# A change to a kernel

A Trainium2 kernel in raw Bass. Each change is traced through the code before it is run; then its result is given, and at the end why.

## The inputs

From the reference program:

~~~python
D_MODEL = 1024
BATCH = 1
SEQ = 256
DEPTH = 2
CHUNK = 64
MEM_LEN = 256
HEAD_GROUP = 64
A_WIDTH = 384
B_WIDTH = 320
C_WIDTH = 320
MIX_WIDTH = A_WIDTH + B_WIDTH + C_WIDTH
N_MIX_GROUPS = MIX_WIDTH // HEAD_GROUP
C_GROUPS = C_WIDTH // HEAD_GROUP
A_KERNEL = 31
B_KERNEL = 3
GMLP_BLOCK = 128
PROJ_WIDTH = 2 * A_WIDTH + 3 * B_WIDTH + 2 * C_WIDTH
X_HEADS = 4
X_HEAD_DIM = D_MODEL // X_HEADS
D_FF = 2816
N_EXPERTS = 8
TOP_K = 2
D_EXPERT = 3584
N_DENSE = (DEPTH + 1) // 2
N_MOE = DEPTH // 2
EPS = 1e-6
DEPTH_2 = 1
MLSTM_HEADS = 4
MLSTM_HEAD_DIM = 256
MLSTM_WIDTH = MLSTM_HEADS * MLSTM_HEAD_DIM
MLSTM_CHUNK = 128
N_GATE_COLS = 4 * MLSTM_HEADS
LRU_WIDTH = D_MODEL
LRU_BLOCKS = 8
LRU_BLOCK_DIM = LRU_WIDTH // LRU_BLOCKS
LRU_C = 8.0
CONV_WIDTH = 4
CONV_PAD = (2, 1)
PEER_HEADS = 8
PEER_N_KEYS = 128
PEER_N_EXPERTS = PEER_N_KEYS * PEER_N_KEYS
PEER_QUERY_DIM = 256
PEER_HALF = PEER_QUERY_DIM // 2
PEER_TOPK = 16
PEER_TOKEN_BLOCK = 128
_drawn_inputs = setup_inputs
def setup_inputs(seed=0):
    out = dict(first_inputs(seed))
    for name, value in second_inputs(seed + 1).items():
        if name != "x":
            out[name + "_2"] = value
    return out
def setup_inputs(seed=0):
    import zlib
    import numpy as np
    out = dict(_drawn_inputs(seed))
    spreads = {}
    factors = {'norm_x_g': 4.779,
     'mlstm_norm_g_2': 13.619,
     'lru_b_r_2': 122.231,
     'lru_b_i_2': 22.607,
     'final_norm_g_2': 22.434,
     'norm2_g_2': 11.514,
     'lru_conv_b_2': 2.976}
    for name, (base, spread) in spreads.items():
        noise = np.random.default_rng([zlib.crc32(name.encode()), seed]).standard_normal(out[name].shape)
        drawn = base * np.exp(spread * noise) if base else spread * noise
        out[name] = __import__('jax').numpy.asarray(drawn.astype(out[name].dtype))
    for name, factor in factors.items():
        out[name] = (out[name] * factor).astype(out[name].dtype)
    return out
~~~

## The kernel

This version passes the check below. Parts that the changes do not touch are left out, as marked.

~~~python
from contextlib import ExitStack
import concourse.bass as bass
from concourse import mybir
from concourse.alu_op_type import AluOpType as ALU
ACT = mybir.ActivationFunctionType
AX = mybir.AxisListType
F32 = mybir.dt.float32
I32 = mybir.dt.int32
F32R = mybir.dt.float32r
U32 = mybir.dt.uint32
P = 128
EPS = 1e-6
DEPTH, D, SEQ = 2, 1024, 256
KT, TB = D // P, SEQ // P
A_W, BC_W = 384, 320
A_TAPS, B_TAPS, C_TAPS = 31, 3, 4
HEADS, HD = 4, 256
FF, N_EXP, EXP_W = 2816, 8, 3584
# ... lines 19 to 35 left out
BATCH_SLOTS = [(PAIR_ROWS * n, PAIR_ROWS) for n in range(TB * BLOCK_BATCHES - 1)] + [(TB * SLOTS - 2, 1), (TB * SLOTS - 1, 1)]
# ... lines 37 to 39 left out
def row_buffers():
    order, rotation = [], [i for i in range(ROW_BUFS) if i not in BUF_JOINS]
    for c in range(TB * SLOTS):
        for i, first in BUF_JOINS.items():
            if c == first:
# ... lines 45 to 58 left out
GATE_UP, DOWN = 4 * CHUNKS, ET // 2
EXP_TILES = GATE_UP + DOWN
FFN_GATE_UP, FFN_DOWN = FT, FT // 2
FFN_TILES = FFN_GATE_UP + FFN_DOWN
# ... lines 63 to 69 stand in the diff
    def __init__(self, pe, banks, group_done, took_sems, loads):
        self.pe, self.banks, self.group_done, self.took_sems = pe, banks, group_done, took_sems
        self.total, self.given = 0, {"v": 0, "a": 0}
        self.after, self.took, self.open = {}, {}, []
# ... lines 74 to 77 left out
    def begin(self, who, key):
# ... lines 79 to 83 left out
        self.took[key] = n + 1
        self.open.append(key)
        return self.banks[who][n % 4]
    def end(self, mm, key=None):
        key = key or self.open[0]
        self.open.remove(key)
        self.total += 1
        self.after[key] = self.total
# ... lines 92 to 104 left out
    def split_tile(self, size, split, dmas=1):
# ... lines 106 to 108 left out
        self.pe.wait_ge(split, j + 1)
# ... lines 110 to 121 left out
        self.given["a"] += EXP_A * (turns - 1)
class Experts:
    def __init__(self, groups, sem, name):
# ... lines 125 to 130 stand in the diff
    def __init__(self, eng, sem):
        self.eng, self.sem, self.n, self.turn, self.per = eng, sem, 0, None, 0
    def value(self, n):
        return n if self.turn is None else n + self.turn * self.per
    def then(self, ins):
        ins.then_inc(self.sem, 1)
        self.n += 1
    def settle(self, back=0):
        if self.n > back:
            self.eng.wait_ge(self.sem, self.value(self.n - back))
    def now(self, ins):
        self.then(ins)
        self.settle()
# ... lines 144 to 149 left out
def two_blocks(nc, t, out):
    with ExitStack() as ctx:
        def sb(name, shape, dt=F32):
            return ctx.enter_context(nc.sbuf_tensor(name, shape, dt))
        def sem(name):
            return ctx.enter_context(nc.semaphore(name))
# ... lines 156 to 167 left out
        squares = sb("squares", [P, KT, SEQ])
        ident = sb("ident", [P, P])
# ... lines 170 to 173 left out
        iota = sb("iota", [P, P])
        gate_bias = sb("gmlp_bias", [P, DEPTH, 3, P])
        spatialT = sb("spatialT", [P, DEPTH, 5, P])
        cols = sb("cols", [P, 474])
        mean_row = sb("neg_mean", [P, SEQ])
        std_row = sb("std", [P, SEQ])
        rstd_row = sb("rstd", [P, SEQ])
        eps = sb("eps", [P, 1])
        router = sb("router", [P, KT, N_EXP])
        small = sb("small", [P, 256])
# ... lines 184 to 187 left out
        def view(off, *shape, extra=False):
            n = 1
            for s in shape:
                n *= s
            assert off + n <= (EXTRA if extra else WORK), (off, shape)
            flat = dense[:, EXTRA_AT + off:EXTRA_AT + off + n] if extra else work[:, off:off + n]
            if len(shape) == 1:
                return flat
            names = "abcd"[:len(shape)]
            kw = {c: s for c, s in zip(names, shape)}
            return flat.rearrange(f"p ({' '.join(names)}) -> p {' '.join(names)}", **kw)
        psum_all = ctx.enter_context(nc.psum_tensor("banks", [P, 8, 512], F32))
        psum = [psum_all[:, i, :] for i in range(8)]
        banks = {"v": psum[0:4], "a": psum[4:8]}
        def pair(bank, n=2, w=SEQ):
# ... lines 203 to 234 left out
        mem_g, kF, vM = view(0, KT, SEQ, extra=True), view(2048, KT, SEQ, extra=True), view(4096, TB, D, extra=True)
        qF = view(2048, KT, SEQ)
        probs = view(8192, HEADS, TB, SEQ)
        probsT = squares[:, :, :].rearrange("p (h m) s -> p h m s", h=HEADS)
        oF = view(0, KT, SEQ)
        def raw_tile(j):
            return raw_tiles[:, j % RING, :]
        def low_tile(j):
            return low_tiles[:, j % RING, :]
        def high_tile(j):
            return high_tiles[:, j % RING, :]
# ... lines 246 to 250 left out
        y_low, o_low = by_k(work_parts[:, Y_AT:Y_AT + KT * SEQ]), by_k(work_parts[:, HID_AT:HID_AT + KT * SEQ])
        attended_high = by_k(work_parts[:, O_HIGH_AT:O_HIGH_AT + KT * SEQ])
        h_gained = view(3 * TILE_F + X_HIGH_AT, KT, SEQ, extra=True)
# ... lines 254 to 271 stand in the diff
        top_raw = small[:, 160:176].bitcast(U32).rearrange("p (b e) -> p b e", b=TB)
        xm_pad = view(0, KT, SEQ + C_TAPS - 1)
        xm_conv = view(2072, KT, SEQ)
        qM, kM = view(4120, KT, SEQ), view(6168, KT, SEQ)
        vL = view(8216, TB, D)
# ... lines 277 to 281 left out
        gate_cols = squares[:, 0, :].rearrange("p (b g r) -> p b g r", b=TB, g=2)
        g_in, g_fo, g_t, g_z, g_w, g_q, g_b, g_a = (squares[0:64, i, :] for i in range(8))
        g_max, g_sum, g_zero, g_one = g_t, g_z, g_w, mean_row[0:64, :]
        a_cols = small[:, 96:224].rearrange("p (b r) -> p b r", b=TB)
        gate_row = small[:, 240:256]
        hM = view(2072, KT, SEQ)
        o_sig = view(0, KT, SEQ, extra=True)
        gain_sq, both_gains = view(0, KT, P), small[:, 224:232]
# ... lines 290 to 296 left out
        lru_t = squares
# ... lines 298 to 324 left out
        final_ss, final_std, final_rstd = (small[:, 32 + 2 * i:34 + 2 * i] for i in range(3))
        row_std, row_rstd = small[:, 40:42], small[:, 42:44]
# ... lines 327 to 330 left out
        dve_step, act_step, pool_step = sem("dve_step"), sem("act_step"), sem("pool_step")
# ... lines 332 to 352 left out
        out_done = sem("out_stored")
        routing_ready = sem("routing_ready")
# ... lines 355 to 362 stand in the diff
        a_ready = sem("gate_rows_ready")
        sel_ready = sem("head_sel_ready")
# ... lines 365 to 397 left out
        EPS_AP = eps[:, 0:1]
        G = None
        passes = []
# ... lines 401 to 411 left out
        def _(pe):
            nonlocal G
            G = Groups(pe, banks, group_done, took_sems, loads)
# ... lines 415 to 429 left out
            def norm_sums(key, parts=4):
                arrived = set()
                def square(k):
                    if k // (KT // parts) not in arrived:
                        arrived.add(k // (KT // parts))
                        pe.wait_ge(sq_ready, seen.next("sq"))
                    return squares[:, k, :]
                sum_features("a", key, square)
            def row_sums(key, parts=4):
                bank = G.begin("a", key)
                first = seen.n.get("sq", 0)
                seen.n["sq"] = first + parts
                for k in range(KT):
                    pe.wait_ge(sq_ready, first + k // (KT // parts) + 1)
                    for b in range(TB):
                        mm = pe.matmul(bank[:, b:b + 1], squares[:, k, b * P:(b + 1) * P], ones[:, 0:1],
                                       start=(k == 0 and b == 0), stop=(k == KT - 1 and b == TB - 1))
                G.end(mm)
# ... lines 448 to 484 left out
            def split_group(bank, tile, widths, high_x, low_x):
                high, low = tile
# ... lines 487 to 510 left out
            def mixer(l):
# ... lines 512 to 550 left out
                for p in range(3):
                    n = 2 if p < 2 else 1
                    first = p * P if p < 2 else BC_W - P
# ... lines 554 to 582 left out
            def key_value(l, i):
                high, low = tile = split_tile(KT, 2 * P)
# ... lines 585 to 632 left out
            def feed_forward():
                norm_sums("ffn_ms")
# ... lines 635 to 642 left out
                for i in range(FFN_DOWN):
                    pe.wait_ge(ffn_hid_split, i + 1)
                    high, low = split_tile(2, D)
                    for r in range(2):
                        f = 2 * i + r
                        for c in range(KT):
                            n_ = slice(c * P, (c + 1) * P)
                            mm = parts(down[c // 2][:, (c % 2) * SEQ:(c % 2 + 1) * SEQ], high[:, r, n_], low[:, r, n_],
# ... lines 651 to 657 left out
            def routing():
                x = normed()
                bank = G.begin("v", "logits")
                for k in range(KT):
                    for b in range(TB):
# ... lines 663 to 669 stand in the diff
                pe.matmul(bank[:, N_EXP:2 * N_EXP], ones[:, :], chosen[:, 0, :], start=True, stop=False)
                pe.matmul(bank[:, N_EXP:2 * N_EXP], tri[:, :], chosen[:, 1, :], start=False, stop=True)
                pe.matmul(bank[:, 2 * N_EXP:3 * N_EXP], ones[:, :], chosen[:, 0, :], start=True, stop=False)
                G.end(pe.matmul(bank[:, 2 * N_EXP:3 * N_EXP], ones[:, :], chosen[:, 1, :], start=False, stop=True))
                for b in range(TB):
                    for half in range(2):
# ... lines 676 to 689 stand in the diff
                                mm = pe.transpose(bank[:, (b + 1) * P:(b + 2) * P], weighted_now[:, b, :], ident[:, :])
# ... lines 691 to 698 stand in the diff
                    def taken(who, key):
                        pe.wait_ge(g.took_sems[who], g.took[key] + e * (EXP_V if who == "v" else EXP_A))
                    def split(j, rows_):
                        pe.wait_ge(g.split, e * EXP_TILES + j + 1)
                        return (a.rearrange("p (k n) -> p k n", k=rows_) for a in (high_tile(j), low_tile(j)))
# ... lines 704 to 707 left out
                    def hidden_transposes(c, bank):
                        taken("v", ("up", c))
                        for i in range(4):
                            mm = pe.transpose(bank[:, i * P:(i + 1) * P], he[:, c % 2, i * P:(i + 1) * P], ident[:, :])
                        g.end(mm, ("hidden", c))
                    for c in range(CHUNKS):
                        for n_, (who, name) in enumerate((("a", "gate"), ("v", "up"))):
                            bank = g.begin(who, (name, c))
                            for half in range(2):
                                high, low = split(4 * c + 2 * n_ + half, KT // 2)
                                for i in range(KT // 2):
                                    k = half * (KT // 2) + i
                                    mm = parts(bank, xe_high[:, k, :], xe_low[:, k, :], high[:, i, :], low[:, i, :], k == 0, k == KT - 1)
# ... lines 721 to 728 left out
                    for d in range(DOWN):
                        if d % 2 == 0:
                            pe.wait_ge(g.hidden_split, e * CHUNKS + d // 2 + 1)
                        high, low = split(GATE_UP + d, 2)
                        for i in range(2):
                            f = 2 * d + i
                            for h in range(2):
                                n_ = slice(h * 512, (h + 1) * 512)
                                mm = parts(halves[h], he_high[:, f, :], he_low[:, f, :], high[:, i, n_], low[:, i, n_], f == 0, f == ET - 1)
                                if f == ET - 1:
                                    g.end(mm, ("down", h))
                        if d < DOWN - 1:
                            mark(mm)
# ... lines 742 to 752 stand in the diff
                    for k in range(KT):
                        if k % 2 == 0:
                            bank = g.begin("v", ("scatter", k // 2))
# ... lines 756 to 759 left out
                g.close(N_EXP)
# ... lines 761 to 766 left out
            passes[:] = [G, Groups(pe, banks, more_done, more_took, [])]
            for g, name in zip(passes, ("experts", "more")):
# ... lines 769 to 774 left out
            with pe.If(overflow > 0):
# ... lines 776 to 778 left out
                for who in "va":
                    pe.wait_ge(more_took[who], passes[1].given[who])
# ... lines 781 to 916 left out
            def peer():
# ... lines 918 to 970 left out
                def mix(b, halves, n):
                    pe.wait_ge(diag_ready, n + 1)
                    first, rows_n = BATCH_SLOTS[n]
# ... lines 974 to 1031 left out
        def _(sp):
            n = resume = 0
            def load(*parts):
# ... lines 1035 to 1038 left out
                for place, src in parts:
                    sp.dma_start(place(raw_tiles[:, slot, :]), src).then_inc(loads[slot], 16)
# ... lines 1041 to 1073 left out
            def expert_tiles(g, e, first, last):
                gate, up, down = (t[n_][0].rearrange("e (k p) n -> p (e k) n", p=P) for n_ in ("moe_w_gate", "moe_w_up", "moe_w_down"))
                for j in range(first, last):
# ... lines 1077 to 1082 left out
                    sp.dma_start(raw_tile(j).rearrange("p (k n) -> p k n", k=src.shape[1]), src).then_inc(g.raw_loads[j % RING], 16)
# ... lines 1084 to 1130 left out
        def _(pool):
            step = Steps(pool, pool_step)
            pool.memset(ones[:, :], 1.0).then_inc(ones_ready, 1)
            step.then(pool.memset(ident[:, :], 0.0))
# ... lines 1135 to 1138 left out
            pool.iota(iota[:, :], [[1, P]], base=0, channel_multiplier=0, allow_small_or_imprecise_dtypes=True)
            step.settle()
            pool.affine_select(out=ident[:, :], in_=ident[:, :], compare_op=ALU.not_equal, fill=1.0, base=0,
                               pattern=[[-1, P]], channel_multiplier=1)
            step.now(pool.affine_select(out=tri[:, :], in_=tri[:, :], compare_op=ALU.is_ge, fill=0.0, base=0,
                                        pattern=[[1, P]], channel_multiplier=-1))
            step.now(pool.affine_select(out=lower[:, :], in_=lower[:, :], compare_op=ALU.is_ge, fill=0.0, base=0,
                                        pattern=[[-1, P]], channel_multiplier=1))
# ... lines 1147 to 1157 stand in the diff
            pool.affine_select(out=s, in_=s, compare_op=ALU.not_equal, fill=1.0, base=0,
                               pattern=[[-32, 2], [-1, 4], [0, P]], channel_multiplier=1).then_inc(sel_ready, 1)
            users = {}
            for c in range(TB * SLOTS):
# ... lines 1162 to 1166 left out
                elif G.row_freed[i]:
                    pool.wait_ge(*G.row_freed[i])
                users[i] = c
                pool.indirect_dma_start(out=pair_row(c).rearrange("p t d -> p (t d)"), out_offset=None,
                                        in_=t["peer_rows"], in_offset=bass.IndirectOffsetOnAxis(ap=rows_at[:, c:c + 1], axis=0)
                                        ).then_inc(gathered[i], 16)
        @block.scalar
        def _(act):
# ... lines 1175 to 1186 left out
            def ready(key):
                round_ahead(key)
                act.wait_ge(group_done, G.after[key])
            def take(ins):
                ins.then_inc(act_took, 1)
            params(act)
            def square(src, n=KT):
                act.activation(squares[:, 0:n, :], src, ACT.Square).then_inc(sq_ready, 1)
# ... lines 1195 to 1197 left out
            def banks_of(key):
                return banks["a"][(G.took[key] - 1) % 4]
            def square_parts():
                return [(squares[:, 2 * g:2 * g + 2, :], hF[:, 2 * g:2 * g + 2, :]) for g in range(4)]
            def norm(key, h_key, gain=None):
                for g, (dst, src) in enumerate(square_parts()):
# ... lines 1204 to 1206 left out
                    if gain is not None:
                        for k in (2 * g, 2 * g + 1):
                            act.activation(x_high[:, k, :], hF[:, k, :], ACT.Copy, scale=gain(k)).then_inc(x_rounded, 1)
# ... lines 1210 to 1215 left out
            def load_memory():
                act.dma_start(mem_hat, t["mem"]).then_inc(memory_loaded, 16)
                act.dma_start(spatialT[:, :, :, :], t["gmlp_ws"]).then_inc(memory_loaded, 16)
# ... lines 1219 to 1221 left out
            def mixer(l):
# ... lines 1223 to 1262 left out
                def layer_norm(name, n, src, last64, kv):
# ... lines 1264 to 1266 left out
                    if last64:
                        step.then(act.activation(squares[:, 0:2, :], src[:, 0:2, :], ACT.Square))
                        act.activation(squares[0:64, 2, :], src[0:64, 2, :], ACT.Square).then_inc(sq_ready, 1)
# ... lines 1270 to 1286 left out
                for g in range(4):
                    ready(("group_ms", l, g))
                    take(act.activation(std8[:, 2 * g:2 * g + 2, :], pair(banks_of(("group_ms", l, g))), ACT.Ln,
                                        bias=EPS_AP, scale=1.0 / 64))
                for g in range(4):
                    act.wait_ge(act_took, G.took["group_ms", l, g])
                    s = std8[:, 2 * g:2 * g + 2, :]
                    act.activation(s, s, ACT.Exp, scale=-0.5).then_inc(group_rstd_ready, 1)
# ... lines 1295 to 1304 left out
            def attention(l):
# ... lines 1306 to 1310 left out
                for h in range(HEADS):
                    act.wait_ge(max_ready, HEADS * l + h + 1)
                    bank = banks_of(("scores", l, h))
                    for b in range(TB):
                        c = h * TB + b
                        ins = act.activation(probs[:, h, b, :], bank[:, b * SEQ:(b + 1) * SEQ], ACT.Exp, bias=small[:, c:c + 1],
                                             scale=HD ** -0.5, accum_out=small[:, 8 + c:9 + c])
                    take(ins)
                for h in range(HEADS):
                    ready(("o", l, h))
                    bank = banks["v"][(G.took["o", l, h] - 1) % 4]
                    act.activation(attended_high[:, 2 * h:2 * h + 2, :], pair(bank), ACT.Copy).then_inc(o_rounded, 1)
            def feed_forward():
                norm("ffn_ms", ("xo", 0), lambda k: c_vec(0, FFN_G, k))
                seen.next("xs")
                for c in range(FFN_GATE_UP // 2):
# ... lines 1327 to 1330 left out
                    take(act.activation(sil[:, c % 2, :, :], pair(banks_of(("ffn", 0, c))), ACT.Silu))
            def routing():
# ... lines 1333 to 1337 left out
                g = passes[0]
                act.wait_ge(*G.before_experts)
                def first_rounds(*js):
                    for j in js:
# ... lines 1342 to 1349 stand in the diff
                    for half in range(2):
# ... lines 1351 to 1357 stand in the diff
                    return banks["a"][(g.took[key] - 1) % 4]
                def took_it(ins):
                    ins.then_inc(g.took_sems["a"], 1)
                def round_tile(e, j):
                    wait_used(act, g, e, j)
                    act.wait_ge(g.raw_loads[j % RING], 16 * (j // RING + 1) + e * (16 * EXP_TILES // RING))
                    act.activation(high_tile(j), raw_tile(j), ACT.Copy).then_inc(g.high, 1)
                def expert(e, follow):
# ... lines 1366 to 1375 left out
                    for j in range(EXP_TILES):
                        if j + EXP_AHEAD < EXP_TILES:
                            round_tile(e, j + EXP_AHEAD)
                        elif follow:
                            round_tile(e + 1, j + EXP_AHEAD - EXP_TILES)
                        if j < GATE_UP and j % 4 == 1:
                            gate(j // 4)
                        elif j <= GATE_UP and j >= 8 and j % 4 == 0:
                            hidden(j // 4 - 2)
                        elif j == GATE_UP + 2:
# ... lines 1386 to 1405 left out
            with act.If(overflow > 0):
                experts(1)
                act.wait_ge(more_took["v"], passes[1].given["v"])
            def mlstm():
# ... lines 1410 to 1417 left out
                act.activation(lam_t, lam_t, ACT.Exp, scale=-1.0).then_inc(exp_done, 1)
# ... lines 1419 to 1422 left out
                act.activation(g_t, g_t, ACT.Exp, scale=-1.0).then_inc(exp_done, 1)
# ... lines 1424 to 1459 left out
            def lru_gate(name, d, groups):
                dst, bias = (lru_a, BR) if name == "r" else (lru_u, BI)
                for g in groups:
                    act.wait_ge(group_done, G.after[name, d, g])
                    for i in range(2):
                        k = 2 * g + i
                        ins = act.activation(dst[:, k, :], banks_of((name, d, g))[:, i * SEQ:(i + 1) * SEQ], ACT.Sigmoid,
                                             bias=col(C2 + bias + 8 * d + k))
                    take(ins)
            def lru():
                for d in range(2):
# ... lines 1471 to 1485 left out
                    act.activation(lru_t[:, :, :], lru_t[:, :, :], ACT.Sqrt).then_inc(lru_s_ready, 1)
# ... lines 1487 to 1505 left out
            def peer():
# ... lines 1507 to 1517 left out
                def share(u):
# ... lines 1519 to 1526 left out
                def final(b):
# ... lines 1528 to 1535 left out
                    act.activation(final_std[:, b:b + 1], final_ss[:, 1:2], ACT.Sqrt, bias=final_ss[:, 0:1], scale=1.0 / D).then_inc(final_std_ready, 1)
                def gelu(n):
# ... lines 1538 to 1540 left out
                    act.activation(acts[:, s], dots[:, s], ACT.Gelu, scale=row_rstd[:, b:b + 1]).then_inc(act_ready, 1)
# ... lines 1542 to 1581 left out
        def _(dve):
            seen = Tally()
            step = Steps(dve, dve_step)
            def ready(key):
                dve.wait_ge(group_done, G.after[key])
            def bank_of(key):
                return banks["v"][(G.took[key] - 1) % 4]
            def take(ins):
                ins.then_inc(dve_took, 1)
# ... lines 1591 to 1593 left out
            def norm(key, gain):
                inverse_std(key)
                for k in range(KT):
                    dve.scalar_tensor_tensor(xF[:, k, :], hF[:, k, :], gain(k), rstd_row[:, :], ALU.mult, ALU.mult).then_inc(x_ready, 1)
# ... lines 1598 to 1600 left out
            def low_ahead(key):
                nonlocal lows
                while lows < len(G.splits) and G.splits[lows] < G.tiles_at[key] + AHEAD:
                    j, n, size = lows, G.splits[lows], G.sizes[lows]
                    dve.wait_ge(tiles_rounded, j + 1)
                    dve.tensor_tensor(low_tiles[:, n % RING, 0:size], raw_tiles[:, n % RING, 0:size],
                                      high_tiles[:, j % HIGH_RING, 0:size].bitcast(F32), ALU.subtract).then_inc(tiles_split, 1)
                    lows += 1
            def split_x():
                n = seen.next("xs") - 1
                for k in range(KT):
                    dve.wait_ge(x_rounded, KT * n + k + 1)
                    dve.tensor_tensor(x_low[:, k, :], xF[:, k, :], x_high[:, k, :].bitcast(F32), ALU.subtract).then_inc(x_split, 1)
# ... lines 1614 to 1631 left out
            def gained_low_parts(g):
                n = seen.n["xs"]
                dve.wait_ge(dve_took, G.took[("xo", 0), g])
                for k in (2 * g, 2 * g + 1):
                    dve.wait_ge(x_rounded, KT * n + k + 1)
                    dve.scalar_tensor_tensor(x_low[:, k, :], hF[:, k, :], c_vec(0, FFN_G, k), x_high[:, k, :].bitcast(F32),
                                             ALU.mult, ALU.subtract).then_inc(x_split, 1)
# ... lines 1639 to 1653 left out
            def memory():
                dve.wait_ge(memory_loaded, 32)
                dve.memset(spatialT[64:P, :, :, 0:64], 0.0).then_inc(mask_ready, 1)
                dve.wait_ge(act_took, G.took["mem_ms"])
                step.now(dve.reciprocal(rstd_row[:, :], std_row[:, :]))
                dve.tensor_tensor(mem_hat, mem_hat, rstd_row[:, :].unsqueeze(1).to_broadcast([P, KT, SEQ]), ALU.mult).then_inc(mem_normed, 1)
            def mixer(l):
# ... lines 1661 to 1667 left out
                for g in range(2):
# ... lines 1669 to 1672 left out
                    else:
                        dve.tensor_tensor(bank[:, 0:SEQ], bank[:, 0:SEQ], rstd_row[:, :], ALU.mult).then_inc(gate_scaled, 1)
# ... lines 1675 to 1686 left out
                dve.tensor_tensor(mem_low, mem_g, mem_high.bitcast(F32), ALU.subtract).then_inc(mem_ready, 1)
# ... lines 1688 to 1708 left out
                dve.tensor_tensor(c_v[0:64, 2, :], c_v[0:64, 2, :], mean_row[0:64, :], ALU.add).then_inc(centred, 1)
# ... lines 1710 to 1726 left out
                for p in range(3):
                    for b in range(TB):
# ... lines 1729 to 1731 left out
                        bias = gate_bias[:, l, p, :]
# ... lines 1733 to 1741 left out
                dve.tensor_tensor(conv_a, conv_a, wide(mean_row[:, :], 3), ALU.add).then_inc(centred, 1)
# ... lines 1743 to 1746 left out
                dve.tensor_tensor(conv_a, conv_a, wide(rstd_row[:, :], 3), ALU.mult).then_inc(ln_ready, 1)
# ... lines 1748 to 1755 left out
                for k in range(KT):
                    dve.wait_ge(y_rounded, KT * l + k + 1)
                    dve.tensor_tensor(y_low[:, k, :], yF[:, k, :], x_high[:, k, :].bitcast(F32), ALU.subtract).then_inc(y_split, 1)
                add_to_residual(("mix_out", l))
            def attention(l):
# ... lines 1761 to 1781 left out
                for h in range(HEADS):
                    dve.wait_ge(o_rounded, HEADS * l + h + 1)
                    s = slice(2 * h, 2 * h + 2)
                    take(dve.tensor_tensor(o_low[:, s, :], pair(bank_of(("o", l, h))), attended_high[:, s, :].bitcast(F32), ALU.subtract))
                add_to_residual(("xo", l), (gained_low_parts, gained_tokens)[l])
            def feed_forward():
# ... lines 1788 to 1790 left out
                for c in range(FFN_GATE_UP // 2):
                    low_ahead(("ffn", 0, c))
                    ready(("ffn", 0, c))
                    gate = pair(banks["a"][(G.took["ffn", 0, c] - 1) % 4])
# ... lines 1795 to 1800 left out
                    dve.wait_ge(dve_took, G.took["ffn", 1, c])
                    step.now(dve.tensor_tensor(h, h, two_rows(), ALU.mult))
                    step.now(dve.tensor_copy(hid_high[:, s, :], h))
# ... lines 1804 to 1809 stand in the diff
                dve.wait_ge(dve_took, G.took["logits"])
                for b in range(TB):
                    step.then(dve.max(top[:, b, :], logits[:, b, :]))
                step.settle()
                for b in range(TB):
                    step.then(dve.max_index(top_raw[:, b, :], top[:, b, :], logits[:, b, :]))
                step.settle()
                step.then(dve.tensor_copy(top_at, top_raw))
                step.now(dve.tensor_tensor(gap, top[:, :, 1], top[:, :, 0], ALU.subtract))
                for b in range(TB):
                    for i, m in ((0, first), (1, second)):
# ... lines 1821 to 1826 stand in the diff
                p8 = bank[:, 0:TB * N_EXP].rearrange("p (b e) -> p b e", b=TB)
                step.now(dve.tensor_tensor(place, p8, chosen, ALU.mult))
                step.then(dve.tensor_scalar(place, place, -1.0, None, ALU.add))
                step.now(dve.tensor_reduce(most, bank[:, 2 * N_EXP:3 * N_EXP], AX.X, ALU.max))
                take(dve.tensor_scalar(extra_flag[:, 0:1], most, float(P), None, ALU.is_gt))
                dve.wait_ge(dve_took, G.took["places"])
                dve.engine_nop().then_inc(routing_ready, 1)
                dve.wait_ge(act_took, G.took["moe_ms"])
                step.now(dve.reciprocal(token_rstd, token_std))
                dve.tensor_tensor(gap, gap, token_rstd, ALU.mult).then_inc(gap_ready, 1)
            def shares():
                dve.wait_ge(ratio_ready, 1)
                step.now(dve.tensor_scalar(total_w, ratio, 1.0, None, ALU.add))
                step.now(dve.reciprocal(w_first, total_w))
                step.now(dve.tensor_tensor(w_second, w_first, ratio, ALU.mult))
                for b in range(TB):
                    step.now(dve.tensor_scalar(share[:, b, :], first[:, b, :], w_first[:, b:b + 1], None, ALU.mult))
                    ins = dve.scalar_tensor_tensor(share[:, b, :], second[:, b, :], w_second[:, b:b + 1], share[:, b, :], ALU.mult, ALU.add)
                    if b < TB - 1:
                        step.then(ins)
                ins.then_inc(share_ready, 1)
            def experts(n):
                g = passes[n]
                def bank_in(key):
                    return banks["v"][(g.took[key] - 1) % 4]
                def took_it(ins):
                    ins.then_inc(g.took_sems["v"], 1)
# ... lines 1854 to 1871 stand in the diff
                def gathered_tokens(n_, key, done):
                    for i, (k, m) in enumerate(((0, 2), (2, 2), (4, 2), (6, 1), (7, 1))):
                        done((key, i))
# ... lines 1875 to 1877 left out
                        if key == "gather" and i == 4:
                            dve.tensor_copy(put, bank_in((key, i))[:, P:3 * P])
                        took_it(dve.tensor_tensor(xe_low[:, k:k + m, :], bank, xe_high[:, k:k + m, :].bitcast(F32), ALU.subtract))
                def expert(e, follow):
# ... lines 1882 to 1888 left out
                    def hidden(c):
                        dve.wait_ge(g.took_sems["a"], g.took["hidden", c] + e * EXP_A)
                        s = slice(4 * c, 4 * c + 4)
                        dve.tensor_tensor(he_low[:, s, :], he_all[:, s, :], he_high[:, s, :].bitcast(F32), ALU.subtract).then_inc(g.hidden_split, 1)
                    for j in range(EXP_TILES):
                        if j + EXP_AHEAD < EXP_TILES:
                            low_part(e, j + EXP_AHEAD)
                        elif follow:
                            low_part(e + 1, j + EXP_AHEAD - EXP_TILES)
                        if j < GATE_UP and j % 4 == 3:
                            up(j // 4)
                        elif j <= GATE_UP + 1 and j >= 9 and j % 4 == 1:
# ... lines 1901 to 1928 stand in the diff
            for l in range(DEPTH):
                mixer(l)
# ... lines 1931 to 1939 left out
            def log1p(q, t_, z, w):
                step.now(dve.tensor_scalar(z, t_, 2.0, None, ALU.add))
# ... lines 1942 to 1945 left out
                for c in (13, 11, 9, 7, 5, 3):
                    step.now(dve.scalar_tensor_tensor(q, q, 1.0 / c, w, ALU.add, ALU.mult))
                step.now(dve.scalar_tensor_tensor(q, q, 1.0, z, ALU.add, ALU.mult))
                step.now(dve.tensor_scalar(q, q, 2.0, None, ALU.mult))
            def mlstm():
# ... lines 1951 to 1961 left out
                dve.tensor_tensor(mean_row[:, :], mean_row[:, :], rstd_row[:, :], ALU.mult).then_inc(scaled_ms_ready, 1)
# ... lines 1963 to 1965 left out
                for k in range(KT):
                    dve.scalar_tensor_tensor(xF[:, k, :], hF[:, k, :], both_gains[:, k:k + 1], mean_row[:, :], ALU.mult, ALU.mult).then_inc(x_ready, 1)
# ... lines 1968 to 1981 left out
                bias = gate_row.rearrange("p (d g h) -> p d g h", d=2, g=2)
# ... lines 1983 to 2009 left out
                dve.tensor_tensor(g_sum, g_b, g_max, ALU.add).then_inc(a_ready, 1)
# ... lines 2011 to 2080 left out
            def lru():
                for d in range(2):
                    dve.wait_ge(act_took, G.took["i", d, 3])
                    dve.tensor_tensor(lru_u, lru_u, xl_conv, ALU.mult).then_inc(gated_ready, 1)
                    if d == 1:
                        dve.wait_ge(xn_rounded, 1)
                        dve.tensor_tensor(x_low, xF[:, :, :], x_high.bitcast(F32), ALU.subtract).then_inc(xn_split, 1)
# ... lines 2088 to 2116 left out
            def merge():
                low_ahead(("merge_l", 3))
                for g in range(4):
                    s = slice(2 * g, 2 * g + 2)
                    dve.wait_ge(yl_rounded, g + 1)
                    dve.tensor_tensor(hl_low[:, s, :], h_l[:, s, :], hl_high[:, s, :].bitcast(F32), ALU.subtract).then_inc(yl_split, 1)
                dve.wait_ge(act_took, G.took["merge_l", 3])
                dve.wait_ge(dve_took, G.took["branch_m", 3])
                for g in range(4):
# ... lines 2126 to 2132 left out
                    dve.tensor_tensor(merged[:, s, :], merged[:, s, :], pair_tmp, ALU.add).then_inc(merged_ready, 1)
                for g in range(4):
                    s = slice(2 * g, 2 * g + 2)
                    dve.wait_ge(merged_rounded, g + 1)
                    dve.tensor_tensor(merged_low[:, s, :], merged[:, s, :], merged_high[:, s, :].bitcast(F32), ALU.subtract).then_inc(merged_split, 1)
# ... lines 2138 to 2169 left out
            def choose_pairs(u):
# ... lines 2171 to 2173 left out
                dve.tensor_scalar(gates[:, u, :], best[:, 0, :], best[:, 0, 0:1], None, ALU.subtract).then_inc(margin_ready, 1)
# ... lines 2175 to 2185 left out
                dve.scalar_tensor_tensor(rows_at[:, u * TOPK:(u + 1) * TOPK], half_key[0], float(PK), half_key[1],
                                         ALU.mult, ALU.add).then_inc(index_ready, 1)
# ... lines 2188 to 2249 left out
def columns(np, a):
# ... lines 2251 to 2290 left out
~~~

## The check

Each version is built for the chip and then run in the instruction-level simulator with its race detector on. The run must end, and the outputs must be finite and agree with the reference within bounds. A version can fail by a data race, a semaphore race, a deadlock, NaN or inf, wrong values, a read of memory that it has not written, or a refusal by the build. The simulator fills memory that was never written with NaN and refuses most reads of bytes that still belong to an earlier tile.

## Change 1, to the kernel above

~~~diff
--- before.py
+++ after.py
@@ -63,7 +63,6 @@
 WARM = 13
 AHEAD = 2
 EXP_AHEAD = 4
-POOL_EXPERTS = 3
 EXP_GROUPS, EXP_V, EXP_A = 32, 16, 16
 EXP_MARKS = 2 * CHUNKS + DOWN - 1
 class Groups:
@@ -125,6 +124,7 @@
         groups.split, groups.high, groups.marked = (sem(f"{name}_{x}") for x in ("tiles_split", "tiles_rounded", "tile_used"))
         groups.x_high, groups.hidden_split = sem(f"{name}_x_rounded"), sem(f"{name}_hidden_split")
         groups.weighted_now_ready = sem(f"{name}_weighted_places_ready")
+        groups.picked = sem(f"{name}_tokens_picked")
         groups.raw_loads = [sem(f"{name}_tile_loaded{i}") for i in range(RING)]
         groups.used, groups.marks = [], EXP_MARKS
 class Steps:
@@ -254,18 +254,20 @@
         hid_high, hid_low = (work_parts[:, HID_AT + i * FT * SEQ:HID_AT + (i + 1) * FT * SEQ].rearrange("p (f s) -> p f s", f=FT) for i in range(2))
         sil, hid = view(4096, 2, 2, SEQ, extra=True), view(5120, 2, 2, SEQ, extra=True)
         xT = view(0, TB, D)
-        pick = view(2048, TB, N_EXP + 1, P)
+        pick = view(2048, TB, P)
         put, weighted_now = squares[:, KT - 1, :], squares[:, KT - 2, :].rearrange("p (b s) -> p b s", b=TB)
         he = view(4352, 2, 512)
         xe_high, xe_low = xe_parts[:, 0, :, :], xe_parts[:, 1, :, :]
         he_high, he_low = (work_parts[:, HE_AT + i * EXP_W:HE_AT + (i + 1) * EXP_W].rearrange("p (a b) -> p a b", b=P) for i in range(2))
         he_all = view(HE_AT + EXP_W, ET, P)
         ye = view(HE_AT + 2 * EXP_W, D)
-        weighted = (spatialT[:, :, :, :].rearrange("p l i s -> p (l i) s")[:, 0:N_EXP, :],
-                    squares[:, 0:4, :].rearrange("p k (i s) -> p (k i) s", i=2))
         def pairs_of(off):
             return small[:, off:off + TB * N_EXP].rearrange("p (b e) -> p b e", b=TB)
-        logits, top, top_at, first, second, chosen, share, place = (pairs_of(16 * i) for i in range(8))
+        logits, top, top_at, first, second, chosen, share = (pairs_of(16 * i) for i in range(7))
+        place_all = small[:, 176:176 + TB * (N_EXP + 1)].rearrange("p (b e) -> p b e", b=TB)
+        place = place_all[:, :, 0:N_EXP]
+        place_next, place_now, share_now = (small[:, 196 + TB * i:196 + TB * (i + 1)] for i in range(3))
+        token_ms = small[:, 238:240]
         gap, ratio, total_w, w_first, w_second = (small[:, 128 + 2 * i:130 + 2 * i] for i in range(5))
         counts, most = small[:, 144:152], small[:, 152:153]
         token_std, token_rstd = small[:, 234:236], small[:, 236:238]
@@ -355,8 +357,8 @@
         chosen_ready = sem("chosen_ready")
         gap_ready = sem("logit_gap_ready")
         ratio_ready = sem("expert_ratio_ready")
-        share_ready, weighted_ready, first_weighted_ready = sem("expert_shares_ready"), sem("weighted_ready"), sem("first_weighted_ready")
-        pick_ready = sem("pick_ready")
+        share_ready, places_padded = sem("expert_shares_ready"), sem("expert_places_padded")
+        token_ms_ready = sem("token_mean_square_ready")
         gain_sq_ready, scaled_ms_ready = sem("squared_gains_ready"), sem("second_norm_ms_ready")
         gates_ready = sem("gate_columns_ready")
         abs_ready, exp_done = sem("abs_ready"), sem("exp_done")
@@ -663,7 +665,7 @@
                         mm = pe.matmul(bank[:, b * N_EXP:(b + 1) * N_EXP], x(k)[:, b * P:(b + 1) * P], router[:, k, :],
                                        start=(k == 0 and b == 0), stop=(k == KT - 1 and b == TB - 1))
                 G.end(mm)
-                row_sums("moe_ms")
+                norm_sums("moe_ms")
                 pe.wait_ge(chosen_ready, 1)
                 bank = G.begin("v", "places")
                 pe.matmul(bank[:, 0:N_EXP], tri[:, :], chosen[:, 0, :], start=True, stop=True)
@@ -676,14 +678,13 @@
                         transposes("a", ("xT", b, half), [(i * P, xF[:, 4 * half + i, b * P:(b + 1) * P]) for i in range(4)])
             def experts(n):
                 g = passes[n]
-                def gather(e, key, groups=range(5), with_put=False):
+                def gather(key, groups=range(5), with_put=False):
                     for i in groups:
                         tiles = ((0, 1), (2, 3), (4, 5), (6,), (7,))[i]
                         bank = g.begin("v", (key, i))
                         for j, k in enumerate(tiles):
                             for b in range(TB):
-                                mm = pe.matmul(bank[:, j * P:(j + 1) * P], xT[:, b, k * P:(k + 1) * P],
-                                               pick[:, b, bass.ds(e, 1), :].rearrange("p o s -> p (o s)"),
+                                mm = pe.matmul(bank[:, j * P:(j + 1) * P], xT[:, b, k * P:(k + 1) * P], pick[:, b, :],
                                                start=(b == 0), stop=(b == TB - 1))
                         if with_put:
                             for b in range(TB):
@@ -691,8 +692,8 @@
                         g.end(mm, (key, i))
                 pe.sem_inc(g.marked, EXP_MARKS)
                 pe.wait_ge(act_took, G.took["xT", TB - 1, 1])
-                pe.wait_ge(pick_ready, 2 * n + 1)
-                gather(0, "first")
+                pe.wait_ge(g.picked, 1)
+                gather("first")
                 pe.wait_ge(g.took_sems["v"], g.took["first", 4])
                 with pe.Fori(0, N_EXP) as e:
                     g.loop(e)
@@ -742,11 +743,11 @@
                         if d == 1:
                             hidden_transposes(CHUNKS - 1, last_hidden)
                         elif d == 4:
-                            pe.wait_ge(pick_ready, 2 * n + 2)
-                            gather(e + 1, "gather", range(4))
+                            pe.wait_ge(g.picked, e + 2)
+                            gather("gather", range(4))
                         elif d == 5:
                             pe.wait_ge(g.weighted_now_ready, e + 1)
-                            gather(e + 1, "gather", (4,), with_put=True)
+                            gather("gather", (4,), with_put=True)
                     g.used.append((g.group_done, g.total, EXP_GROUPS))
                     taken("v", ("gather", 4))
                     taken("a", ("down", 1))
@@ -1147,11 +1148,6 @@
             step.now(pool.memset(half_ones[0:64, 0:64], 1.0))
             step.now(pool.memset(half_ones[64:P, 64:P], 1.0))
             pool.memset(small[:, 0:1], 0.0).then_inc(consts_ready, 1)
-            pool.wait_ge(share_ready, 1)
-            for b in range(TB):
-                for e in range(POOL_EXPERTS):
-                    ins = pool.tensor_scalar(weighted[b][:, e, :], iota[:, :], place[:, b, e:e + 1], share[:, b, e:e + 1], ALU.is_equal, ALU.mult)
-            ins.then_inc(first_weighted_ready, 1)
             pool.wait_ge(x_ready, KT * N_NORMS)
             s = head_sel[0:64, :, :]
             step.now(pool.memset(s, 0.0))
@@ -1342,8 +1338,9 @@
                         act.wait_ge(g.raw_loads[j], 16)
                         act.activation(high_tile(j), raw_tile(j), ACT.Copy).then_inc(g.high, 1)
                 first_rounds(0)
-                ready("moe_ms")
-                take(act.activation(token_std, banks_of("moe_ms")[:, 0:TB], ACT.Sqrt, bias=EPS_AP, scale=1.0 / D))
+                act.wait_ge(token_ms_ready, 1)
+                take(act.activation(token_std, token_ms, ACT.Sqrt, bias=EPS_AP, scale=1.0 / D))
+                first_rounds(1)
                 act.wait_ge(gap_ready, 1)
                 act.activation(ratio, gap, ACT.Exp).then_inc(ratio_ready, 1)
                 for b in range(TB):
@@ -1351,7 +1348,7 @@
                         ready(("xT", b, half))
                         take(act.activation(xT[:, b, half * 512:(half + 1) * 512], banks_of(("xT", b, half))[:, :], ACT.Copy,
                                             scale=token_rstd[:, b:b + 1]))
-                first_rounds(1, 2, 3)
+                first_rounds(2, 3)
             def experts(n):
                 g = passes[n]
                 def bank_in(key):
@@ -1804,6 +1801,7 @@
                     dve.tensor_tensor(hid_low[:, s, :], h, hid_high[:, s, :].bitcast(F32), ALU.subtract).then_inc(ffn_hid_split, 1)
                 add_to_residual("ffn_down")
             def routing():
+                g = passes[0]
                 ready("logits")
                 b8 = bank_of("logits")[:, 0:TB * N_EXP].rearrange("p (b e) -> p b e", b=TB)
                 take(dve.tensor_copy(logits, b8))
@@ -1821,6 +1819,15 @@
                         step.then(dve.tensor_scalar(m[:, b, :], iota[:, 0:N_EXP], top_at[:, b, i:i + 1], None, ALU.is_equal))
                 step.settle()
                 dve.tensor_tensor(chosen, first, second, ALU.add).then_inc(chosen_ready, 1)
+                dve.memset(place_all[:, :, N_EXP:], -1.0).then_inc(places_padded, 1)
+                dve.wait_ge(g.high, 1)
+                dve.tensor_tensor(low_tile(0), raw_tile(0), high_tile(0).bitcast(F32), ALU.subtract).then_inc(g.split, 1)
+                ready("moe_ms")
+                bank = banks["a"][(G.took["moe_ms"] - 1) % 4]
+                for b, junk in ((0, mean_row), (1, rstd_row)):
+                    ins = dve.tensor_tensor_reduce(junk[:, 0:P], bank[:, b * P:(b + 1) * P], ident[:, :], 1.0, 0.0, ALU.mult, ALU.add,
+                                                   token_ms[:, b:b + 1])
+                ins.then_inc(token_ms_ready, 1)
                 ready("places")
                 dve.wait_ge(chosen_ready, 1)
                 bank = bank_of("places")
@@ -1854,18 +1861,23 @@
                 if n:
                     dve.tensor_scalar(place, place, -float(P), None, ALU.add).then_inc(more_places, 1)
                     dve.wait_ge(more_places, 1)
-                def picks(es):
+                dve.wait_ge(places_padded, 1)
+                def picks(places):
                     for b in range(TB):
-                        for e in es:
-                            ins = dve.tensor_scalar(pick[:, b, e, :], iota[:, :], place[:, b, e:e + 1], None, ALU.is_equal)
-                    ins.then_inc(pick_ready, 1)
-                picks(range(1))
-                def weigh(es):
+                        ins = dve.tensor_scalar(pick[:, b, :], iota[:, :], places[b], None, ALU.is_equal)
+                    ins.then_inc(g.picked, 1)
+                picks([place[:, b, 0:1] for b in range(TB)])
+                def expert_columns(e):
+                    for o, a in ((place_next, place_all[:, :, bass.ds(e + 1, 1)]), (place_now, place_all[:, :, bass.ds(e, 1)]),
+                                 (share_now, share[:, :, bass.ds(e, 1)])):
+                        step.then(dve.tensor_copy(o, a.rearrange("p b o -> p (b o)")))
+                    step.settle()
+                def expert_places():
+                    picks([place_next[:, b:b + 1] for b in range(TB)])
                     for b in range(TB):
-                        for e in es:
-                            ins = dve.tensor_scalar(weighted[b][:, e, :], iota[:, :], place[:, b, e:e + 1], share[:, b, e:e + 1],
-                                                    ALU.is_equal, ALU.mult)
-                    ins.then_inc(weighted_ready, 1)
+                        ins = dve.tensor_scalar(weighted_now[:, b, :], iota[:, :], place_now[:, b:b + 1], share_now[:, b:b + 1],
+                                                ALU.is_equal, ALU.mult)
+                    ins.then_inc(g.weighted_now_ready, 1)
                 def low_part(e, j):
                     dve.wait_ge(g.high, e * EXP_TILES + j + 1)
                     dve.tensor_tensor(low_tile(j), raw_tile(j), high_tile(j).bitcast(F32), ALU.subtract).then_inc(g.split, 1)
@@ -1901,28 +1913,24 @@
                             hidden(j // 4 - 2)
                         elif j == GATE_UP + 3:
                             hidden(CHUNKS - 1)
+                        elif j == 4:
+                            expert_columns(e)
                         elif j == 6:
-                            for b in range(TB):
-                                ins = dve.tensor_copy(weighted_now[:, b, :], weighted[b][:, bass.ds(e, 1), :].rearrange("p o s -> p (o s)"))
-                            ins.then_inc(g.weighted_now_ready, 1)
+                            expert_places()
                         elif j == GATE_UP + 5:
                             gathered_tokens(e + 1, "gather", done)
                     for k in range(4):
                         done(("scatter", k))
                         s = hF[:, 2 * k:2 * k + 2, :]
                         took_it(dve.tensor_tensor(s, pair(bank_in(("scatter", k))), s, ALU.add))
-                low_part(0, 0)
+                for j in range(1 if n == 0 else 0, 2):
+                    low_part(0, j)
                 gathered_tokens(0, "first", lambda key: dve.wait_ge(g.group_done, g.after[key]))
-                for j in range(1, EXP_AHEAD):
+                for j in range(2, EXP_AHEAD):
                     low_part(0, j)
                 if n == 0:
                     shares()
-                dve.memset(pick[:, :, N_EXP, :], 0.0)
-                picks(range(1, N_EXP))
                 dve.wait_ge(share_ready, 1)
-                weigh(range(POOL_EXPERTS if n == 0 else 0, N_EXP))
-                dve.wait_ge(weighted_ready, n + 1)
-                dve.wait_ge(first_weighted_ready, 1)
                 with dve.Fori(0, N_EXP - 1) as e:
                     expert(e, True)
                 expert(N_EXP - 1, False)
~~~

### Trace

**Step 1. Inventory, in diff order.**
- `POOL_EXPERTS` is removed, and `g.picked` is added per pass.
- `pick` shrinks to `[P, TB, P]`, and the `weighted` buffers go.
- `place_all` is at `small` 176..193. `place_next`, `place_now` and `share_now` are at 196..201, and `token_ms` is at 238..239.
- `weighted_ready`, `first_weighted_ready` and `pick_ready` go. `places_padded` and `token_ms_ready` come.
- PE: `row_sums("moe_ms")` becomes `norm_sums`, and `gather` reads the single `pick` and waits on `g.picked`.
- Pool: the three-expert weighting block goes.
- ACT: `token_std` comes from `token_ms`, and tile round 1 moves earlier.
- DVE routing: padding, an early low tile 0, and two `tensor_tensor_reduce`.
- DVE experts: `expert_columns` at j == 4 (three `step.then`, one `step.settle`) and `expert_places` at j == 6.

**Step 2. Are the new `small` ranges disjoint?** `place_all` has 2 × 9 = 18 columns, 176..193. `top_raw` ends at 175. The next columns are 196..201. `token_std` and `token_rstd` take 234..237, `token_ms` takes 238..239, and `gate_row` starts at 240. `a_cols` (96..223) belongs to `mlstm`, later. The printed names do not clash in use.

**Step 3. Mean square.** `norm_sums` consumes four `sq_ready` values, as `row_sums` with `parts=4` did. The routing code reads a 256-column result from the "a" bank. Multiplying block b by `ident` and adding selects column b*128+p on partition p, the sum for that token. Only one tensor input is in PSUM. DVE waits `ready("moe_ms")`, and ACT waits `token_ms_ready` before its `take`, so the bank is released after the DVE reads. `mean_row` and `rstd_row` serve as junk outputs, and no printed routing line needs their old values. The argument order of `tensor_tensor_reduce` is not settled by the printed text.

**Step 4. Early low tile 0.** ACT waits `G.before_experts`, then `first_rounds(0)` increments `g.high`, and DVE waits `g.high` at 1. That ACT work precedes its wait on `token_ms_ready`, so no cycle forms. In pass 0 `range(1, 2)` and `range(2, 4)` give splits 1, 2 and 3 after split 0. Pass 1 does 0, 1, then 2, 3. Both orders match the PE's tile counts.

**Step 5. Padding.** Expert 7 reads `place_all[:, :, 8]`, columns 184 and 193, set to -1 under `places_padded`. `iota` never equals -1, so `pick` becomes zero for the nonexistent expert 8. Pass 1 subtracts 128 only from `place`, and the pad stays -1. `bass.ds(e + 1, 1)` stays in bounds.

**Step 6. Can the single `pick` be overwritten early?** The first picks give `g.picked` = 1, and PE runs `gather("first")`. DVE takes all "first" groups before entering the loop. At e = 0, j == 6 the picks raise it to 2, and PE waits `e + 2` = 2. At e = 3 it waits for 5, and at e = 7 for 9, with 1 + 8 increments made. The gather of expert e ends before `gathered_tokens(e + 1, "gather", done)` finishes, and the next write of `pick` follows that on DVE. Order is present.

**Step 7. `weighted_now`.** It is written at j == 6, the same point as the old copy, with the same semaphore and count `e + 1`. Its ordering with the PE transposes does not move.

**Step 8. Operand form.** In the two copies from `place_all`, `"p b o -> p (b o)"` groups b with step 9 and a unit dimension o. The address set is a legal single step of 9. Whether the builder merges across a unit dimension is not visible, so no fault is claimed from it.

**Step 9. Do the new step waits count loop trips?** `then` does `ins.then_inc(self.sem, 1)` and `self.n += 1`, and `value` returns `n` if `self.turn is None`, else `n + self.turn * self.per`. The Python body under `with dve.Fori(0, N_EXP - 1) as e` is built once and runs seven times. Let the count before it be N.
- Trip 0: three increments reach N+3, and the wait is for N+3. Correct.
- Trip 1: the semaphore starts at N+3. With `turn` None the wait is again N+3, already met before any copy of this trip ends.
- Trip 6: N+18 at the start, the same wait for N+3.
- Last `expert(7, False)`: the builder's n is N+6, while the semaphore is already N+21.

The needed setting is `turn = e`, `per = 3`, plus an advance of n by 18 after the loop. No changed line provides either, and the printed lines around `Fori` hold only `expert(e, True)`.

**Step 10. Could an omitted line supply it?** The start of `expert` is left out. A `per` of 3 would have to stand there already, though none of the old loop's printed DVE actions uses `step`. The old copy into `weighted_now` used a separate semaphore. The printed lines after the loop also do not advance `step.n` by 18. The hidden part leaves some doubt only.

**Step 11. Does other ordering protect the copies?** In trip 1, `place_next` is written at j == 4 and read at j == 6 as a pointer scalar. Between them `low_part` waits `g.high`, an ACT count for older tiles, and nothing printed there waits for the column copies. The Trainium skill's VectorE page states that DRAIN does not make a same-engine read-after-write safe: such pairs need a semaphore, even though one intervening op was measured to remove the staleness. Real values may therefore survive, but the dependency has no valid wait.

**Step 12. After the experts.** Pass 0 leaves 7·3 + 3 = 24 new increments, against 6 counted. Building pass 1 adds 6 to n even if the `If` is skipped: 12 counted against 24 real. That is no hang, since the semaphore is ahead. But later `step.now` chains, such as `log1p`, where each line after the first reads what the line before it wrote, would have waits 12 counts too low. Those back-to-back read-after-write pairs would be unordered whatever happened in step 11.

**Step 13. Removed waits.** `first_weighted_ready` ordered the Pool writes of `weighted`, and both are gone. `share_ready` is still waited on by DVE before the loop, which covers `share_now`. Pool now goes straight to its `x_ready` wait. This closes.

**Step 14. Weighing.** Routing, picks and padding hold. The fault met first should be in trip 1: `expert_places` reads columns whose copies are guarded only by a stale step wait, with the later step chains following. The increments all come from DVE in order, so this is an unordered memory access more than a clash of increments. Forecast: a data race, with doubt from the omitted head of `expert` and from the builder's merging rule.

Verdict before the run: it fails with a data race (chance of passing: 36 in 100).

### Result

The version failed with a data race.

~~~text
RaceCondition: Single-core race (core 0)
READ(small) without proper synchronization with prior op WRITE(small) which is DVE instruction #764, but this READ is only synchronized with DVE instructions through #759.
Prior Instruction I-15732 : DVE TensorCopy out=[dt.float32@small_set+196:[[256, 128], [1, 2]]] in=[dt.float32@small_set:R[DVE_tmp_15737][[256, 128], [9, 2]]]  update:S[dve_step]++1
Current Instruction I-15762 : DVE TensorScalarPtr out=[dt.float32@work_set+2048:[[13848, 128], [1, 128]]] in=[dt.float32@iota_set:[[128, 128], [1, 128]], dt.float32@small_set+196:[[256, 128], [1, 1]]] op0=AluOpType.is_equal reverse0=False op1=AluOpType.bypass reverse1=False apply_transpose=False is_tensor_scalar_addr=False is_scalar_tensor_tensor=False is_tensor_tensor_scan=False negate_second_output=False 
~~~

## Trying a fix

Step 9 found it. The write, I-15732, is the copy into `place_next` (`small`+196, input step 9, increment on `dve_step`); the read, I-15762, is `picks` on that column. Synchronization reaches DVE #759, the write is #764. The repair tried here uses trip-dependent counts, without step 12's drift; `g.picked`, with all uses printed, can carry them.

~~~diff
--- before.py
+++ after.py
@@ -744,5 +744,5 @@
                             hidden_transposes(CHUNKS - 1, last_hidden)
                         elif d == 4:
-                            pe.wait_ge(g.picked, e + 2)
+                            pe.wait_ge(g.picked, e * 4 + 5)
                             gather("gather", range(4))
                         elif d == 5:
@@ -1871,6 +1871,6 @@
                     for o, a in ((place_next, place_all[:, :, bass.ds(e + 1, 1)]), (place_now, place_all[:, :, bass.ds(e, 1)]),
                                  (share_now, share[:, :, bass.ds(e, 1)])):
-                        step.then(dve.tensor_copy(o, a.rearrange("p b o -> p (b o)")))
-                    step.settle()
+                        dve.tensor_copy(o, a.rearrange("p b o -> p (b o)")).then_inc(g.picked, 1)
+                    dve.wait_ge(g.picked, e * 4 + 4)
                 def expert_places():
                     picks([place_next[:, b:b + 1] for b in range(TB)])
~~~

`g.picked` stands at 4e + 1 before a trip; three copies bring it to the awaited 4e + 4, and `picks` to PE's 4e + 5. The next trip's copies follow DVE's wait for gather group 4, hence PE's wait. `step.n` no longer moves in the experts, so a skipped pass 1 costs no count, and no semaphore is added. The remaining risk is a fault in later trips or in pass 1 that the early stop hid. Chance of passing: 86 in 100.

The patched version passed the check.

The run confirms the loop-aware waits within the check; the patched version was not run on a chip. The patch cures the fault. The DVE wait stands where `step.settle()` stood, and the change is kept whole. One sentence of the forecast is false: "`step.n` no longer moves in the experts". `shares()` still moves it when n is 0, outside the loop and in step with `dve_step`.

## Why change 1 failed

Where each trip of a hardware loop raises a semaphore and nothing lowers it, a wait on it inside the loop orders a trip's own writes from the second trip on only if its target grows with the trip. The rule follows from the code: the body is built once, and `value` adds a trip term only when `turn` is set.

Before the change the loop made no per-expert scalar columns. Its copy into `weighted_now` read buffers filled before the loop, behind `dve.wait_ge(weighted_ready, n + 1)` and, for the three experts that Pool weighted, `dve.wait_ge(first_weighted_ready, 1)`.

The Trainium skill's VectorE page states that DRAIN does not make such a same-engine read-after-write safe, and that one intervening op removed the staleness it measured. Here at least two `low_part` subtractions intervene, so harm on a chip from this pair is unclear.

The trace in hindsight. The forecast was right, by the real cause. Step 9 decided it: N+3 at every trip, N+21 after seven, N+6 built after the last expert; all recount correctly.

Step 11 is false in "an ACT count for older tiles": between the copies at j == 4 and the picks at j == 6, `low_part` waits for tiles 9 and 10, ahead of j.

Step 12 recounts: 24 increments against 6, or 12 counted with pass 1 skipped. That second fault is absent from the patched version; no run showed it separately.

Step 10's doubt about the left-out head of `expert` is settled: nothing there rescued the wait. Step 8's doubt is settled too: the builder accepted the copy's input as a single step of 9. Step 3 left the argument order of `tensor_tensor_reduce` open; the patched version keeps it and passes.

To carry over. When a helper that counts increments at build time is called inside a hardware loop, compute its wait target for the second trip and its count after the loop; where nothing lowers the semaphore, without a term in the loop variable the wait is already met from the second trip on.
